# A change to a kernel

A Trainium2 kernel in Tile. Each change is traced through the code before it is run; then its result is given, and at the end why.

## The inputs

From the reference program:

~~~python
D_MODEL = 1024
BATCH = 1
SEQ = 256
DEPTH = 2
N_MEM = 256
N_MIXERS = 2
D_MIX = D_MODEL
XA_HEADS = 4
XA_HEAD_DIM = D_MODEL // 16
D_XA = XA_HEADS * XA_HEAD_DIM
D_TOK = D_MIX - D_XA
CONV_WIDTH = 3
ML_HEADS = 4
ML_HEAD_DIM = D_TOK // ML_HEADS
ML_CHUNK = 64
QK_CONV_WIDTH = 4
D_FF = 256 * int(math.ceil(8 * D_MODEL / 3 / 256))
LN_EPS = 1e-5
DEEPNORM_ALPHA = (2.0 * DEPTH) ** 0.25
DEEPNORM_BETA = (8.0 * DEPTH) ** -0.25
N_CONV_LAYERS = (DEPTH + 1) // 2
N_MLSTM_LAYERS = DEPTH // 2
D_IN_CONV = 3 * D_TOK + D_XA
D_IN_MLSTM = 4 * D_TOK + 2 * ML_HEADS + D_XA
kernel_name = "hybrid_shortconv_mlstm_memxattn_macaron_deepnorm"
_drawn_inputs = setup_inputs
def setup_inputs(seed: int = 0) -> dict:
    key = jax.random.key(seed)
    ks = jax.random.split(key, 20)
    nrm = jax.random.normal
    f32 = jnp.float32
    x = nrm(ks[0], (BATCH, SEQ, D_MODEL), f32)
    mem = nrm(ks[1], (BATCH, N_MEM, D_MODEL), f32)
    ln_g = 1.0 + 0.02 * nrm(ks[2], (DEPTH, 3, D_MODEL), f32)
    ln_b = 0.02 * nrm(ks[3], (DEPTH, 3, D_MODEL), f32)
    ffn_w_gate = nrm(ks[4], (DEPTH, 2, D_MODEL, D_FF), f32) * D_MODEL ** -0.5
    ffn_w_up = nrm(ks[5], (DEPTH, 2, D_MODEL, D_FF), f32) * D_MODEL ** -0.5
    ffn_w_down = nrm(ks[6], (DEPTH, 2, D_FF, D_MODEL), f32) * (D_FF ** -0.5 * DEEPNORM_BETA)
    w_kv_mem = nrm(ks[7], (DEPTH, D_MODEL, 2 * D_XA), f32) * D_MODEL ** -0.5
    w_out = nrm(ks[8], (DEPTH, D_MIX, D_MODEL), f32) * (D_MIX ** -0.5 * DEEPNORM_BETA)
    w_in_conv = nrm(ks[9], (N_CONV_LAYERS, D_MODEL, D_IN_CONV), f32) * D_MODEL ** -0.5
    conv_w = nrm(ks[10], (N_CONV_LAYERS, CONV_WIDTH, D_TOK), f32) * CONV_WIDTH ** -0.5
    w_in_mlstm = nrm(ks[11], (N_MLSTM_LAYERS, D_MODEL, D_IN_MLSTM), f32) * D_MODEL ** -0.5
    w_in_mlstm = w_in_mlstm.at[:, :, 4 * D_TOK:4 * D_TOK + 2 * ML_HEADS].multiply(0.1)
    b_i = 0.1 * nrm(ks[12], (N_MLSTM_LAYERS, ML_HEADS), f32)
    b_f = jnp.linspace(3.0, 6.0, ML_HEADS, dtype=f32) + 0.1 * nrm(ks[13], (N_MLSTM_LAYERS, ML_HEADS), f32)
    b_gates = jnp.concatenate([b_i, b_f], -1)
    qk_conv_w = nrm(ks[14], (N_MLSTM_LAYERS, QK_CONV_WIDTH, 2 * D_TOK), f32) * QK_CONV_WIDTH ** -0.5
    head_norm_g = 1.0 + 0.02 * nrm(ks[15], (N_MLSTM_LAYERS, ML_HEADS, ML_HEAD_DIM), f32)
    return {"x": x, "mem": mem, "ln_g": ln_g, "ln_b": ln_b,
            "ffn_w_gate": ffn_w_gate, "ffn_w_up": ffn_w_up, "ffn_w_down": ffn_w_down,
            "w_kv_mem": w_kv_mem, "w_out": w_out,
            "w_in_conv": w_in_conv, "conv_w": conv_w,
            "w_in_mlstm": w_in_mlstm, "b_gates": b_gates,
            "qk_conv_w": qk_conv_w, "head_norm_g": head_norm_g}
def setup_inputs(seed=0):
    import zlib
    import numpy as np
    out = dict(_drawn_inputs(seed))
    spreads = {}
    factors = {}
    for name, (base, spread) in spreads.items():
        noise = np.random.default_rng([zlib.crc32(name.encode()), seed]).standard_normal(out[name].shape)
        drawn = base * np.exp(spread * noise) if base else spread * noise
        out[name] = __import__('jax').numpy.asarray(drawn.astype(out[name].dtype))
    for name, factor in factors.items():
        out[name] = (out[name] * factor).astype(out[name].dtype)
    return out
~~~

## The kernel

This version passes the check below.

~~~python
from contextlib import ExitStack
import concourse.bass as bass
import concourse.tile as tile
from concourse import mybir
from concourse.masks import make_identity
from concourse._compat import with_exitstack
F32 = mybir.dt.float32
F32R = mybir.dt.float32r
AF = mybir.ActivationFunctionType
ALU = mybir.AluOpType
AX = mybir.AxisListType
P = 128
T = 256
D = 1024
KC = D // P
DFF = 2816
NG = DFF // 256
DTOK = 768
DH = 192
NH = 4
ALPHA = 4.0 ** 0.25
EPS = 1e-5
TAIL = 3
SPLIT = 1024
WARM = 16
@with_exitstack
def trunk(ctx: ExitStack, tc: tile.TileContext, d, out):
    nc = tc.nc
    pe, act, dve, pool = nc.tensor, nc.scalar, nc.vector, nc.gpsimd
    consts = ctx.enter_context(tc.tile_pool(name="consts", bufs=1))
    rawp = ctx.enter_context(tc.tile_pool(name="rawp", bufs=3))
    wp = ctx.enter_context(tc.tile_pool(name="wp", bufs=5))
    actp = ctx.enter_context(tc.tile_pool(name="actp", bufs=2))
    hp = ctx.enter_context(tc.tile_pool(name="hp", bufs=5))
    zp = ctx.enter_context(tc.tile_pool(name="zp", bufs=2))
    lnp = ctx.enter_context(tc.tile_pool(name="lnp", bufs=1))
    tp = ctx.enter_context(tc.tile_pool(name="tp", bufs=8))
    sp = ctx.enter_context(tc.tile_pool(name="sp", bufs=3))
    psy = ctx.enter_context(tc.tile_pool(name="psy", bufs=4, space=bass.MemoryType.PSUM))
    psm = ctx.enter_context(tc.tile_pool(name="psm", bufs=4, space=bass.MemoryType.PSUM))
    def ybank(name):
        return psy.tile([P, 512], F32, tag="y", name=name)
    def mbank(name):
        return psm.tile([P, 512], F32, tag="mm", name=name)
    def tmp(name):
        return tp.tile([P, 512], F32, tag="t", name=name)
    pieces = []
    def downs_after(g, xs):
        if g < max(xs, 1) or g > NG - TAIL:
            return []
        return list(range(g)) if g == xs else [g - 1]
    def ffn_pieces(l, j, xs):
        for g in range(NG):
            for kh in range(2):
                pieces.append((("gu", l, j, g, kh), d["wgu"][l, j, g, kh], 2048))
            for q in downs_after(g, xs):
                pieces.append((("wd", l, j, q), d["wd"][l, j, q], 2048))
        for g in range(NG - TAIL, NG):
            pieces.append((("wd", l, j, g), d["wd"][l, j, g], 2048))
    ffn_pieces(0, 0, 0)
    pieces.append((("mem",), d["memT"], 2048))
    for q in range(4):
        pieces.append((("kv", q), d["wkv"][q], 2048))
    for i in range(10):
        pieces.append((("wc", i), d["wconv"][i], 2048))
    for i in range(4):
        pieces.append((("wo", 0, i), d["wout"][0, i], 2048))
    ffn_pieces(0, 1, 2)
    ffn_pieces(1, 0, 2)
    for i in range(4):
        pieces.append((("wop", i), d["wop"][i], 1552))
    order = [("wm", 0), ("wv", 0, 0), ("wv", 0, 1)] + [("wm", i) for i in (1, 4, 2, 5, 3, 6)]
    for key in order + [("wv", 1, 0), ("wv", 1, 1)]:
        src = d["wm"][key[1]] if key[0] == "wm" else d["wv"][key[1], key[2]]
        pieces.append((key, src, 2048 if key[0] == "wm" else 1536))
    for i in range(4):
        pieces.append((("wo", 1, i), d["wout"][1, i], 2048))
    ffn_pieces(1, 1, 2)
    state = {"next": 0, "used": 0}
    made = {}
    def split(raw, h, l):
        act.activation(h, raw, AF.Copy)
        dve.tensor_sub(l, raw, h.bitcast(F32))
    def new_act(name):
        return actp.tile([P, KC, 2, T], F32R, tag="a", name=name)
    def split_act(raw, a, k0, n):
        split(raw.rearrange("p (k t) -> p k t", k=n), a[:, k0:k0 + n, 0], a[:, k0:k0 + n, 1])
    def trace_piece(first=False):
        n = state["next"]
        if n >= len(pieces):
            return
        key, src, width = pieces[n]
        raw = rawp.tile([P, 2048], F32, tag="raw", name=f"raw{n}")
        state["next"] = n + 1
        if key == ("mem",):
            nc.sync.dma_start(raw, src)
            made[key] = new_act("memT")
            for q in range(2):
                split_act(raw[:, 1024 * q:1024 * q + 1024], made[key], 4 * q, 4)
            return
        h = wp.tile([P, 2048], F32R, tag="wh", name=f"wh{n}")
        l = wp.tile([P, 2048], F32R, tag="wl", name=f"wl{n}")
        made[key] = (h, l)
        if first:
            return raw, src, h, l
        if n >= 6:
            nc.sync.dma_start(raw[:, :width], src)
        for c in range(0, width, SPLIT):
            s = slice(c, min(c + SPLIT, width))
            if n < 6:
                nc.sync.dma_start(raw[:, s], src[:, s])
            split(raw[:, s], h[:, s], l[:, s])
    def get(*key):
        while state["next"] < len(pieces) and state["next"] <= state["used"] + 1:
            trace_piece()
        assert pieces[state["used"]][0] == key, (pieces[state["used"]][0], key)
        state["used"] += 1
        return made.pop(key)
    warm = consts.tile([P, 256], F32R, name="warm")
    dve.memset(warm.bitcast(F32), 0.0)
    act.activation(warm[:, :1], warm[:, :1].bitcast(F32), AF.Silu)
    wb = mbank("warm")
    for _ in range(WARM):
        pe.matmul(wb[:, :256], warm[:, :P], warm, start=True, stop=True)
    x_raw = [zp.tile([P, D], F32, tag="z", name=f"xraw{q}") for q in range(2)]
    x0 = new_act("x0")
    first = [trace_piece(first=True) for _ in range(2)]
    for k in range(KC):
        xr = x_raw[k // 4][:, (k % 4) * T:(k % 4) * T + T]
        nc.sync.dma_start(xr, d["xT"][:, k * T:(k + 1) * T])
        raw, src, h, l = first[k // 4]
        s = slice((k % 4) * 512, (k % 4) * 512 + 512)
        nc.sync.dma_start(raw[:, s], src[:, s])
        split_act(xr, x0, k, 1)
        split(raw[:, s], h[:, s], l[:, s])
    cur = {"x": x0}
    ident = consts.tile([P, P], F32, name="ident")
    make_identity(nc, ident)
    xnat = consts.tile([P, 2, D], F32, name="xnat")
    cw = consts.tile([P, 6, 3], F32, name="cw")
    qcw = consts.tile([P, 12, 4], F32, name="qcw")
    bg = consts.tile([P, 8], F32, name="bg")
    mhalf = consts.tile([P, NH], F32, name="mhalf")
    pool.memset(mhalf, -0.5)
    def mm3(o, a, b, start, stop):
        ah, al = a
        bh, bl = b
        pe.matmul(o, ah, bh, start=start, stop=False)
        pe.matmul(o, ah, bl, start=False, stop=False)
        pe.matmul(o, al, bh, start=False, stop=stop)
    def mmw(bank, w, a, start, stop):
        pe.matmul(bank, w[0], a.rearrange("p c t -> p (c t)"), start=start, stop=False)
        pe.matmul(bank[:, :T], w[1], a[:, 0], start=False, stop=stop)
    def comb(o, bank):
        act.activation(o, bank[:, T:], AF.Copy)
        dve.tensor_add(o, o, bank[:, :T])
    def tsl(t):
        return slice(t * P, (t + 1) * P)
    def xpart(k, t):
        return cur["x"][:, k, 0, tsl(t)], cur["x"][:, k, 1, tsl(t)]
    def load_ln(i):
        gb = lnp.tile([P, 2, D], F32, tag="gb", name=f"gb{i}")
        nc.sync.dma_start(gb, bass.AP(tensor=d["lngb"].tensor, offset=d["lngb"].offset + i * 2 * D,
                                      ap=[[0, P], [1, 2 * D]]))
        return gb
    def rstd_of(var, n, name):
        v = sp.tile([P, n], F32, tag="ve", name=name + "v")
        dve.tensor_scalar(v, var, EPS, None, op0=ALU.add)
        r = sp.tile([P, n], F32, tag="rs", name=name + "r")
        pool.tensor_tensor(r, v, mhalf[:, :n], op=ALU.pow)
        return r
    lns = {}
    def ln_half(i, t, h, y):
        if h == 0:
            lns[i, t] = (zp.tile([P, D], F32, tag="z", name=f"z{i}_{t}"),
                         sp.tile([P, 2, 6], F32, tag="st", name=f"st{i}_{t}"))
        z, st = lns[i, t]
        s = slice(512 * h, 512 * h + 512)
        dve.scalar_tensor_tensor(z[:, s], xnat[:, t, s], ALPHA, y, op0=ALU.mult, op1=ALU.add)
        dve.bn_stats(st[:, h, :], z[:, s])
    def ln_finish(i, t, gb, nx):
        z, st = lns.pop((i, t))
        mv = sp.tile([P, 2], F32, tag="mv", name=f"mv{i}_{t}")
        dve.bn_aggr(mv, st)
        r = rstd_of(mv[:, 1:2], 1, f"ln{i}_{t}")
        for h in range(2):
            s = slice(512 * h, 512 * h + 512)
            dve.scalar_tensor_tensor(z[:, s], z[:, s], mv[:, 0:1], gb[:, 0, s],
                                     op0=ALU.subtract, op1=ALU.mult)
            dve.scalar_tensor_tensor(xnat[:, t, s], z[:, s], r, gb[:, 1, s],
                                     op0=ALU.mult, op1=ALU.add)
            if nx is None:
                (nc.sync if h == 0 else nc.scalar).dma_start(out[tsl(t), s], xnat[:, t, s])
        def transposes():
            for h in range(2):
                b = mbank(f"xt{i}_{t}_{h}")
                for c in range(4):
                    k = 4 * h + c
                    pe.transpose(b[:, c * P:(c + 1) * P], xnat[:, t, k * P:(k + 1) * P], ident)
                to_parts(nx, 4 * h, 4, t, b)
        return transposes
    def norm_both(i, gb, nx, tail):
        tr = None
        for t in range(2):
            tail(t)
            tr = ln_finish(i, t, gb, nx)
            if t == 0 and nx is not None:
                tr()
        cur["x"], cur["pending"] = nx, tr
    def pending():
        cur.pop("pending")()
    def to_parts(a, k0, n, t, bank):
        bv = bank[:, :n * P].rearrange("p (c t) -> p c t", c=n)
        hh = a[:, k0:k0 + n, 0, tsl(t)]
        act.activation(hh, bv, AF.Copy)
        dve.tensor_sub(a[:, k0:k0 + n, 1, tsl(t)], bv, hh.bitcast(F32))
    def ffn(l, j, xs_groups, i, last=False):
        hT = {}
        y = {}
        def new_h(g):
            hT[g] = hp.tile([P, 2, 2, T], F32R, tag="h", name=f"h{l}{j}_{g}")
        def gu_ws(g, outer=False):
            w = [get("gu", l, j, g, 0), get("gu", l, j, g, 1)]
            new_h(g)
            banks = {}
            def mm(fc, m, k):
                if k == 0:
                    bank = ybank if outer and g == 0 else mbank
                    banks[fc, m] = bank(f"gu{l}{j}_{g}_{fc}{m}")
                c0 = (k % 4) * 512 + m * 256 + fc * P
                wk = w[k // 4]
                mmw(banks[fc, m], (wk[0][:, c0:c0 + P], wk[1][:, c0:c0 + P]), cur["x"][:, k],
                    k == 0, k == KC - 1)
            if outer:
                for k in range(KC):
                    for fc in range(2):
                        for m in range(2):
                            mm(fc, m, k)
            for fc in range(2):
                t_ = tmp(f"s{l}{j}_{g}_{fc}")
                for m in range(2):
                    if not outer:
                        for k in range(KC):
                            mm(fc, m, k)
                    comb(t_[:, m * 256:(m + 1) * 256], banks[fc, m])
                    if m == 0:
                        act.activation(t_[:, :256], t_[:, :256], AF.Silu)
                dve.scalar_tensor_tensor(t_[:, 256:], t_[:, :256], 0.5, t_[:, 256:],
                                         op0=ALU.mult, op1=ALU.mult)
                hh = hT[g][:, 0, fc, :]
                act.activation(hh, t_[:, 256:], AF.Copy)
                dve.tensor_sub(hT[g][:, 1, fc, :], t_[:, 256:], hh.bitcast(F32))
        xsw = {}
        def gu_xs(g, t, mid=None):
            if t == 0:
                xsw[g] = [get("gu", l, j, g, 0), get("gu", l, j, g, 1)]
                new_h(g)
            w = xsw[g]
            b = mbank(f"gx{l}{j}_{g}_{t}")
            for k in range(KC):
                wk = w[k // 4]
                s = slice((k % 4) * 512, (k % 4) * 512 + 512)
                mm3(b, xpart(k, t), (wk[0][:, s], wk[1][:, s]), k == 0, k == KC - 1)
                if k == 5 and mid:
                    mid()
            t_ = tmp(f"sx{l}{j}_{g}_{t}")
            act.activation(t_[:, :256], b[:, :256], AF.Silu)
            dve.scalar_tensor_tensor(t_[:, 256:], t_[:, :256], 0.5, b[:, 256:],
                                     op0=ALU.mult, op1=ALU.mult)
            def rest():
                hx(g, t, t_)
            return rest
        def hx(g, t, t_):
            tb = mbank(f"hx{l}{j}_{g}_{t}")
            for fc in range(2):
                pe.transpose(tb[:, fc * P:(fc + 1) * P], t_[:, 256 + fc * P:256 + (fc + 1) * P], ident)
            tv = tb[:, :256].rearrange("p (c t) -> p c t", c=2)
            hh = hT[g][:, 0, :, tsl(t)]
            act.activation(hh, tv, AF.Copy)
            dve.tensor_sub(hT[g][:, 1, :, tsl(t)], tv, hh.bitcast(F32))
        def down(g, t, hs, w):
            for fc in range(2):
                a = (hT[g][:, 0, fc, tsl(t)], hT[g][:, 1, fc, tsl(t)])
                for h in hs:
                    if (t, h) not in y:
                        y[t, h] = ybank(f"y{l}{j}_{t}{h}")
                    s = slice(fc * D + 512 * h, fc * D + 512 * h + 512)
                    mm3(y[t, h], a, (w[0][:, s], w[1][:, s]), g == 0 and fc == 0,
                        g == NG - 1 and fc == 1)
        late = []
        for t in range(2):
            for g in range(xs_groups):
                late.append(gu_xs(g, t, pending if (t, g) == (0, xs_groups - 1) else None))
                if len(late) > 1:
                    late.pop(0)()
        for g in range(NG):
            if g == 2:
                if i == 0:
                    late_loads()
                gb = load_ln(i)
            if g >= xs_groups:
                gu_ws(g, outer=(l, j) == (0, 0) and g < 2)
                while late:
                    late.pop(0)()
            for q in downs_after(g, xs_groups):
                w = get("wd", l, j, q)
                for t in range(2):
                    down(q, t, (0, 1), w)
        nx = None if last else new_act(f"x{i}")
        ws = {g: get("wd", l, j, g) for g in range(NG - TAIL, NG)}
        def tail(t):
            for h in range(2):
                for g in range(NG - TAIL, NG):
                    down(g, t, (h,), ws[g])
                ln_half(i, t, h, y[t, h])
        norm_both(i, gb, nx, tail)
    kvs = {}
    def mem_kv(mem):
        w = [get("kv", q) for q in range(4)]
        for l in range(2):
            kvs[l] = (consts.tile([P, 2, T], F32, name=f"kT{l}"), consts.tile([P, 2, T], F32, name=f"vm{l}"))
        for c in range(4):
            b = mbank(f"kb{c}")
            for k in range(KC):
                s = slice((k % 2) * D + c * P, (k % 2) * D + (c + 1) * P)
                wk = w[k // 2]
                mmw(b, (wk[0][:, s], wk[1][:, s]), mem[:, k], k == 0, k == KC - 1)
            comb(kvs[c // 2][0][:, c % 2], b)
        pending()
        for c in range(2):
            b = mbank(f"vb{c}")
            for k in range(KC):
                s = slice((k % 2) * D + 512, (k % 2) * D + 1024)
                wk = w[k // 2]
                mm3(b, (mem[:, k, 0, tsl(c)], mem[:, k, 1, tsl(c)]), (wk[0][:, s], wk[1][:, s]),
                    k == 0, k == KC - 1)
            for l in range(2):
                act.activation(kvs[l][1][:, c], b[:, l * 256:(l + 1) * 256], AF.Copy)
    def proj_direct(w, name, use, mid=None):
        b = mbank(name)
        for c in range(2):
            if c and mid:
                mid()
            o = b[:, c * T:(c + 1) * T]
            for k in range(KC):
                s = slice(k * 256 + c * P, k * 256 + (c + 1) * P)
                a = cur["x"][:, k]
                pe.matmul(o, w[0][:, s], a[:, 0], start=k == 0, stop=False)
                pe.matmul(o, w[0][:, s], a[:, 1], start=False, stop=False)
                pe.matmul(o, w[1][:, s], a[:, 0], start=False, stop=k == KC - 1)
            use(c, o)
    def proj_ws(w, name, use, mid=None):
        for c in range(2):
            if c and mid:
                mid()
            b = mbank(f"{name}_{c}")
            for k in range(KC):
                s = slice(k * 256 + c * P, k * 256 + (c + 1) * P)
                mmw(b, (w[0][:, s], w[1][:, s]), cur["x"][:, k], k == 0, k == KC - 1)
            use(c, b)
    def proj_to(o, w, name):
        proj_ws(w, name, lambda c, b: comb(o[:, c * T:(c + 1) * T], b))
    class Xattn:
        def __init__(self, l, w, mix, mid=None):
            self.l, self.mix = l, mix
            self.kT, self.v = kvs[l]
            self.qT = tmp(f"xqT{l}")
            self.p = {}
            def use(c, b):
                o = self.qT[:, c * T:(c + 1) * T]
                act.activation(o, b[:, T:], AF.Copy, scale=0.125)
                dve.scalar_tensor_tensor(o, b[:, :T], 0.125, o, op0=ALU.mult, op1=ALU.add)
            proj_ws(w, f"xq{l}", use, mid)
        def scores(self, c):
            sc = [ybank(f"sc{self.l}_{c}{e}") for e in range(2)]
            for t in range(2):
                for e in range(2):
                    r = slice(64 * e, 64 * e + 64)
                    pe.matmul(sc[e][:, t * 256:(t + 1) * 256],
                              self.qT[r, c * 256 + t * P:c * 256 + (t + 1) * P],
                              self.kT[r, c, :], start=True, stop=True)
            for e in range(2):
                n = f"{self.l}_{c}{e}"
                b = sc[e]
                nm = sp.tile([P, 2], F32, tag="nm", name="nm" + n)
                dve.tensor_reduce(nm, b.rearrange("p (t m) -> p t m", t=2), axis=AX.X, op=ALU.max,
                                  negate=True)
                p = tmp("p" + n)
                sm = sp.tile([P, 2], F32, tag="sm", name="sm" + n)
                for t in range(2):
                    act.activation(p[:, t * 256:(t + 1) * 256], b[:, t * 256:(t + 1) * 256], AF.Exp,
                                   bias=nm[:, t:t + 1], accum_out=sm[:, t:t + 1])
                ri = sp.tile([P, 2], F32, tag="ri", name="ri" + n)
                dve.reciprocal(ri, sm)
                for t in range(2):
                    dve.tensor_scalar_mul(p[:, t * 256:(t + 1) * 256], p[:, t * 256:(t + 1) * 256],
                                          ri[:, t:t + 1])
                self.p[c, e] = p
        def turn(self, c):
            for e in range(2):
                n = f"{self.l}_{c}{e}"
                p = self.p[c, e]
                tb = mbank("pT" + n)
                for mc in range(2):
                    for t in range(2):
                        pe.transpose(tb[:, mc * 256 + t * P:mc * 256 + (t + 1) * P],
                                     p[:, t * 256 + mc * P:t * 256 + (mc + 1) * P], ident)
                act.activation(p, tb, AF.Copy)
        def values(self, c):
            ob = ybank(f"xo{self.l}_{c}")
            for e in range(2):
                p = self.p.pop((c, e))
                h0 = (2 * c + e) * 64
                for mc in range(2):
                    pe.matmul(ob[64 * e:64 * e + 64, :256], self.v[:, mc, h0:h0 + 64],
                              p[:, mc * 256:(mc + 1) * 256], start=mc == 0, stop=mc == 1)
            hh = self.mix[:, 6 + c, 0]
            act.activation(hh, ob[:, :256], AF.Copy)
            dve.tensor_sub(self.mix[:, 6 + c, 1], ob[:, :256], hh.bitcast(F32))
    ORDER = [6, 7, 0, 1, 2, 3, 4, 5]
    class OutProj:
        def __init__(self, l, mix, i):
            self.l, self.mix, self.i = l, mix, i
            self.y, self.ws = {}, {}
        def part(self, q, t, hs):
            w = self.ws[q]
            for c in range(2):
                k = ORDER[2 * q + c]
                for h in hs:
                    if (t, h) not in self.y:
                        self.y[t, h] = ybank(f"yo{self.l}_{t}{h}")
                    s = slice(c * D + 512 * h, c * D + 512 * h + 512)
                    mm3(self.y[t, h], (self.mix[:, k, 0, tsl(t)], self.mix[:, k, 1, tsl(t)]),
                        (w[0][:, s], w[1][:, s]), q == 0 and c == 0, q == 3 and c == 1)
        def head(self, q=0):
            self.ws[q] = get("wo", self.l, q)
            for t in range(2):
                self.part(q, t, (0, 1))
        def rest(self, gb):
            first = len(self.ws)
            for q in range(first, 4):
                self.ws[q] = get("wo", self.l, q)
            nx = new_act(f"x{self.i}")
            def tail(t):
                for h in range(2):
                    for q in range(first, 4):
                        self.part(q, t, (h,))
                    ln_half(self.i, t, h, self.y[t, h])
            norm_both(self.i, gb, nx, tail)
    def conv_mixer(mix, between):
        for i in range(3):
            cg = tmp(f"cgs{i}")
            proj_to(cg, get("wc", 1 + 3 * i), f"cg{i}")
            between[i]()
            tt = tmp(f"ct{i}")
            proj_to(tt, get("wc", 2 + 3 * i), f"cx{i}")
            dve.tensor_mul(tt, cg, tt)
            r = tmp(f"cr{i}")
            for c in range(2):
                o = c * 256
                w = [cw[:, 2 * i + c, q:q + 1] for q in range(3)]
                act.activation(r[:, o:o + 256], tt[:, o:o + 256], AF.Copy, scale=w[2])
                for q, sh in ((0, 2), (1, 1)):
                    dve.scalar_tensor_tensor(r[:, o + sh:o + 256], tt[:, o:o + 256 - sh], w[q],
                                             r[:, o + sh:o + 256], op0=ALU.mult, op1=ALU.add)
            bt = tmp(f"cb{i}")
            proj_to(bt, get("wc", 3 + 3 * i), f"cb{i}")
            dve.tensor_mul(r, r, bt)
            rv = r.rearrange("p (c t) -> p c t", c=2)
            hh = mix[:, 2 * i:2 * i + 2, 0]
            act.activation(hh, rv, AF.Copy)
            dve.tensor_sub(mix[:, 2 * i:2 * i + 2, 1], rv, hh.bitcast(F32))
    lo, hi, al = slice(0, 64), slice(64, 128), slice(0, 128)
    HP = [((0, al), (1, lo)), ((1, hi), (2, al)), ((3, al), (4, lo)), ((4, hi), (5, al))]
    def mlstm_mixer(mix, i):
        hnb = rawp.tile([P, 2048], F32, tag="raw", name="hnb")
        nc.sync.dma_start(hnb[:, :DTOK], bass.AP(tensor=d["hng"].tensor, offset=d["hng"].offset,
                                                 ap=[[0, P], [1, DTOK]]))
        w = [get("wop", q) for q in range(4)]
        gn = sp.tile([P, 2, 8], F32, tag="gn", name="gn", bufs=1)
        ogs = None
        for t in range(2):
            banks = [ybank(f"op{t}{h}") for h in range(2)]
            for k in range(KC):
                for h in range(2):
                    n = 392 if h else 384
                    s = slice((k % 2) * 776 + 384 * h, (k % 2) * 776 + 384 * h + n)
                    mm3(banks[h][:, :n], xpart(k, t), (w[k // 2][0][:, s], w[k // 2][1][:, s]),
                        k == 0, k == KC - 1)
                if (t, k) == (0, 6):
                    pending()
            if ogs is None:
                ogt = lnp.tile([P, 2, D], F32, tag="gb", name="og").rearrange("p t c -> p (t c)")
                ogs = [ogt[:, q * DTOK:(q + 1) * DTOK] for q in range(2)]
            dve.tensor_add(gn[:, t], banks[1][:, 384:392], bg)
            for h in range(2):
                act.activation(ogs[t][:, 384 * h:384 * h + 384], banks[h][:, :384], AF.Sigmoid)
            pool.tensor_mul(ogs[t], ogs[t], hnb[:, :DTOK])
        rows = [zp.tile([P, D], F32, tag="z", name=f"rows{q}").rearrange("p (n t) -> p n t", n=4)
                for q in range(2)]
        pool.memset(rows[1][:NH, 2, :], 1.0)
        li, f, e, u = [rows[0][:NH, n, :] for n in range(4)]
        lf, tt, aa, mm_ = [rows[1][:NH, n, :] for n in range(4)]
        decays = rawp.tile([P, 2048], F32, tag="raw", name="decays")
        E = [decays[:, h * 384:(h + 1) * 384] for h in range(4)]
        def gate_rows():
            b = mbank("grows")
            for t in range(2):
                for m in range(2):
                    pe.transpose(b[:NH, m * T + t * P:m * T + (t + 1) * P], gn[:, t, 4 * m:4 * m + 4], ident)
            act.activation(rows[0][:NH, 0:2, :], b[:NH].rearrange("p (m t) -> p m t", m=2), AF.Copy)
            dve.scalar_tensor_tensor(tt, f, -1.0, f, op0=ALU.mult, op1=ALU.min)
            act.activation(e, tt, AF.Exp)
            dve.tensor_scalar(u, e, 1.0, None, op0=ALU.add)
            act.activation(lf, u, AF.Ln)
            dve.scalar_tensor_tensor(e, u, -1.0, e, op0=ALU.add, op1=ALU.subtract)
            dve.reciprocal(u, u)
            dve.tensor_mul(e, e, u)
            dve.scalar_tensor_tensor(tt, f, 0.0, e, op0=ALU.min, op1=ALU.add)
            dve.tensor_sub(lf, tt, lf)
            dve.tensor_tensor_scan(f, aa, lf, 0.0, op0=ALU.mult, op1=ALU.add)
            dve.tensor_sub(aa, li, f)
            dve.tensor_tensor_scan(tt, aa, aa, 0.0, op0=ALU.max, op1=ALU.max)
            dve.tensor_scalar(e, tt, -1.0, None, op0=ALU.mult)
            dve.tensor_sub(mm_, e, f)
        cols = sp.tile([P, 2, 8], F32, tag="cols", name="cols", bufs=1)
        ecol = sp.tile([P, 2, NH], F32, tag="ecol", name="ecol", bufs=1)
        def columns():
            cb = mbank("cols")
            for t in range(2):
                pe.transpose(cb[:, 8 * t:8 * t + NH], aa[:, tsl(t)], ident[:NH, :NH])
                pe.transpose(cb[:, 8 * t + NH:8 * t + 8], mm_[:, tsl(t)], ident[:NH, :NH])
            dve.tensor_copy(cols.rearrange("p t c -> p (t c)"), cb[:, :16])
            act.activation(ecol, cols[:, :, NH:], AF.Exp)
        def decay(h0):
            nb = mbank(f"negm{h0}")
            for h in (h0, h0 + 1):
                o = nb[:, (h - h0) * T:(h - h0) * T + T]
                pe.matmul(o, ident[:NH, h:h + 1].to_broadcast([NH, P]), e, start=True, stop=True)
                Et = E[h]
                for t in range(2):
                    dve.tensor_add(Et[:, 256 * t:256 * t + P], o[:, tsl(t)], mask)
                    act.activation(Et[:, 256 * t:256 * t + P], Et[:, 256 * t:256 * t + P], AF.Exp,
                                   bias=cols[:, t, h:h + 1])
                act.activation(Et[:, P:256], o[:, P:], AF.Exp, bias=cols[:, 0, h:h + 1])
        qk = [hp.tile([P, 2, 2, T], F32, tag="h", name=f"qk{n}") for n in range(3)]
        def qk_piece(which, i, mid=None):
            r = tmp(f"qr{which}{i}")
            def use(c, b):
                o = c * 256
                w = [qcw[:, 6 * which + 2 * i + c, q:q + 1] for q in range(4)]
                act.activation(r[:, o:o + 256], b, AF.Copy, scale=w[3])
                for q, sh in ((0, 3), (1, 2), (2, 1)):
                    dve.scalar_tensor_tensor(r[:, o + sh:o + 256], b[:, :256 - sh], w[q],
                                             r[:, o + sh:o + 256], op0=ALU.mult, op1=ALU.add)
            proj_direct(get("wm", (1 if which else 4) + i), f"qkp{which}{i}", use, mid)
            return lambda: act.activation(qk[i][:, which].rearrange("p c t -> p (c t)"), r, AF.Silu)
        def qkc(c, which, r, s):
            return qk[c // 2][r, which, c % 2, s]
        def mscores(h):
            b = ybank(f"ms{h}")
            for s in range(2):
                o = b[:, 0:256] if s == 0 else b[:, 256:384]
                ts_ = slice(0, 256) if s == 0 else slice(P, 256)
                for n, (c, r) in enumerate(HP[h]):
                    pe.matmul(o, qkc(c, 1, r, tsl(s)), qkc(c, 0, r, ts_), start=n == 0, stop=n == 1)
            dve.scalar_tensor_tensor(E[h][:, :384], b[:, :384], DH ** -0.5, E[h][:, :384],
                                     op0=ALU.mult, op1=ALU.mult)
        hts = {}
        def numer(t, a):
            if a == 0:
                hts[t] = zp.tile([P, DTOK], F32, tag="z", name=f"ht{t}")
            ht = hts[t]
            n = f"{t}{a}"
            r = sp.tile([P, 2], F32, tag="dn", name="dn" + n)
            st = sp.tile([P, 2, 6], F32, tag="hst", name="hst" + n)
            mv = sp.tile([P, 2, 2], F32, tag="hmv", name="hmv" + n)
            b = mbank("num" + n)
            bv = b[:, :386].rearrange("p (a e) -> p a e", a=2)
            for c in range(2):
                h = 2 * a + c
                for s in range(t + 1):
                    lhs = E[h][:, 256:384] if s == 1 else E[h][:, tsl(t)]
                    pe.matmul(bv[:, c, :], lhs, v1[s][:, h, :], start=s == 0, stop=s == t)
            dve.tensor_copy(r, bv[:, :, DH])
            dve.scalar_tensor_tensor(r, r, -1.0, r, op0=ALU.mult, op1=ALU.max)
            dve.tensor_tensor(r, r, ecol[:, t, 2 * a:2 * a + 2], op=ALU.max)
            dve.reciprocal(r, r)
            dve.tensor_tensor(ht[:, 384 * a:384 * a + 384].rearrange("p (a e) -> p a e", a=2),
                              bv[:, :, :DH], r[:, :, None].to_broadcast([P, 2, DH]), op=ALU.mult)
            for c in range(2):
                h = 2 * a + c
                dve.bn_stats(st[:, c, :], ht[:, DH * h:DH * h + DH])
                dve.bn_aggr(mv[:, c, :], st[:, c, :])
            rs = rstd_of(mv[:, :, 1], 2, "hn" + n)
            for c in range(2):
                s = slice(DH * (2 * a + c), DH * (2 * a + c) + DH)
                dve.tensor_scalar(ht[:, s], ht[:, s], mv[:, c, 0:1], rs[:, c:c + 1],
                                  op0=ALU.subtract, op1=ALU.mult)
            s = slice(384 * a, 384 * a + 384)
            dve.tensor_mul(ogs[t][:, s], ogs[t][:, s], ht[:, s])
        v1 = [hp.tile([P, NH, DH + 1], F32, tag="h", name=f"v1_{t}") for t in range(2)]
        for t in range(2):
            pool.memset(v1[t][:, :, DH:], 1.0)
        vw = {}
        def values(h, t):
            if t == 0:
                vw[h] = [get("wv", h, q) for q in range(2)]
            b = ybank(f"v{t}{h}")
            for k in range(KC):
                w = vw[h][k // 4]
                s = slice((k % 4) * 384, (k % 4) * 384 + 384)
                mm3(b[:, :384], xpart(k, t), (w[0][:, s], w[1][:, s]), k == 0, k == KC - 1)
            act.activation(v1[t][:, 2 * h:2 * h + 2, :DH], b[:, :384].rearrange("p (a e) -> p a e", a=2),
                           AF.Copy)
        def tokens(t, h):
            b = mbank(f"tk{t}{h}")
            for c in range(3):
                pe.transpose(b[:, c * P:(c + 1) * P], ogs[t][:, (3 * h + c) * P:(3 * h + c + 1) * P],
                             ident)
            to_parts(mix, 3 * h, 3, t, b)
        xa = Xattn(1, get("wm", 0), mix, gate_rows)
        values(0, 0)
        values(0, 1)
        late = [qk_piece(1, 0, lambda: xa.scores(0))]
        xa.scores(1)
        columns()
        def first():
            decay(0)
        late.append(qk_piece(0, 0, first))
        decay(2)
        for f_ in late:
            f_()
        qk_piece(1, 1)()
        xa.turn(0)
        qk_piece(0, 1, lambda: (xa.values(0), xa.turn(1)))()
        qk_piece(1, 2, lambda: mscores(0))()
        xa.values(1)
        qk_piece(0, 2, lambda: mscores(1))()
        values(1, 0)
        values(1, 1)
        mscores(2)
        mscores(3)
        numer(0, 0)
        numer(1, 0)
        o = OutProj(1, mix, i)
        o.head(0)
        numer(0, 1)
        tokens(0, 0)
        numer(1, 1)
        tokens(1, 0)
        o.head(1)
        tokens(0, 1)
        tokens(1, 1)
        o.rest(load_ln(i))
    def late_loads():
        nc.sync.dma_start(xnat, d["xnat"])
        nc.sync.dma_start(cw, d["cw"])
        nc.sync.dma_start(qcw, d["qcw"])
        nc.sync.dma_start(bg, bass.AP(tensor=d["bg"].tensor, offset=d["bg"].offset, ap=[[0, P], [1, 8]]))
    mask = consts.tile([P, P], F32, name="mask")
    pool.memset(mask, 0.0)
    pool.affine_select(out=mask, in_=mask, pattern=[[1, P]], compare_op=ALU.is_ge, fill=-1e30,
                       base=0, channel_multiplier=-1)
    ffn(0, 0, 0, 0)
    mem = get("mem")
    mem_kv(mem)
    mix = new_act("mix0")
    xa = Xattn(0, get("wc", 0), mix)
    gb = load_ln(1)
    def scores():
        xa.scores(0)
        xa.scores(1)
    def values(c):
        xa.turn(c)
        xa.values(c)
    conv_mixer(mix, [scores, lambda: values(0), lambda: values(1)])
    o = OutProj(0, mix, 1)
    o.head()
    o.rest(gb)
    ffn(0, 1, 2, 2)
    ffn(1, 0, 2, 3)
    mlstm_mixer(new_act("mix1"), 4)
    ffn(1, 1, 2, 5, last=True)
def _layouts(i):
    import numpy as np
    c = np.ascontiguousarray
    a = {}
    def colmajor(w, width):
        n = w.shape[1] // width
        return c(w.reshape(KC, P, n, width).transpose(2, 1, 0, 3).reshape(n, P, KC * width))
    a["xT"] = c(i["x"][0].T.reshape(KC, P, T).transpose(1, 0, 2).reshape(P, KC * T))
    a["memT"] = c(i["mem"][0].T.reshape(KC, P, T).transpose(1, 0, 2).reshape(P, KC * T))
    a["xnat"] = c(i["x"][0].reshape(2, P, D).transpose(1, 0, 2))
    a["lngb"] = c(np.stack([i["ln_g"], i["ln_b"]], axis=2).reshape(6, 2, D))
    g = np.stack([i["ffn_w_gate"], i["ffn_w_up"]], axis=3)
    g = g.reshape(2, 2, 2, 4, P, 2, NG, 256)
    a["wgu"] = c(g.transpose(0, 1, 6, 2, 4, 3, 5, 7).reshape(2, 2, NG, 2, P, 2048))
    a["wd"] = c(i["ffn_w_down"].reshape(2, 2, NG, 2, P, D).transpose(0, 1, 2, 4, 3, 5)
                .reshape(2, 2, NG, P, 2048))
    a["wkv"] = c(i["w_kv_mem"].reshape(2, 4, 2, P, 2, 256).transpose(1, 3, 2, 4, 0, 5).reshape(4, P, 2048))
    a["wout"] = c(i["w_out"].reshape(2, KC, P, D)[:, [6, 7, 0, 1, 2, 3, 4, 5]]
                  .reshape(2, 4, 2, P, D).transpose(0, 1, 3, 2, 4).reshape(2, 4, P, 2048))
    wc = colmajor(i["w_in_conv"][0], 256)
    a["wconv"] = c(wc[[9, 3, 6, 0, 4, 7, 1, 5, 8, 2]])
    wm = i["w_in_mlstm"][0]
    a["wop"] = c(wm[:, 2304:3080].reshape(4, 2, P, 776).transpose(0, 2, 1, 3).reshape(4, P, 1552))
    a["wv"] = c(wm[:, 1536:2304].reshape(2, 4, P, 2, 384).transpose(3, 0, 2, 1, 4).reshape(2, 2, P, 1536))
    qk = colmajor(c(wm[:, :1536]), 256)
    xq = colmajor(c(wm[:, 3080:3336]), 256)
    a["wm"] = c(np.concatenate([xq, qk[3:6], qk[0:3]], axis=0))
    a["cw"] = c(i["conv_w"][0].reshape(3, 6, P).transpose(2, 1, 0))
    a["qcw"] = c(i["qk_conv_w"][0].reshape(4, 12, P).transpose(2, 1, 0))
    a["bg"] = c(i["b_gates"][0].reshape(8))
    a["hng"] = c(i["head_norm_g"][0].reshape(DTOK))
    return a
def kernel(**inputs):
    import numpy as np
    import concourse.bacc as bacc
    from concourse.bass_utils import run_bass_kernel_spmd
    arrays = _layouts({k: np.asarray(v) for k, v in inputs.items()})
    nc = bacc.Bacc("TRN2", target_bir_lowering=False, num_devices=1)
    d = {k: nc.dram_tensor(f"in_{k}", v.shape, mybir.dt.from_np(v.dtype), kind="ExternalInput").ap()
         for k, v in arrays.items()}
    out = nc.dram_tensor("out", (T, D), F32, kind="ExternalOutput").ap()
    with tile.TileContext(nc) as tc:
        trunk(tc, d, out)
    r = run_bass_kernel_spmd(nc, [{f"in_{k}": v for k, v in arrays.items()}], core_ids=[0])
    return r.results[0]["out"].reshape(1, T, D)
~~~

## The check

Each version is built for the chip and then run in the instruction-level simulator with its race detector on. The run must end, and the outputs must be finite and agree with the reference within bounds. A version can fail by a data race, a semaphore race, a deadlock, NaN or inf, wrong values, a read of memory that it has not written, or a refusal by the build. The simulator fills memory that was never written with NaN and refuses most reads of bytes that still belong to an earlier tile. Tile gives a tile its slot at its first write; tiles of one tag take their slots in the order in which the code first writes them, while other ready work may be reordered; a deadlock over slots is found when the kernel is built.

## Change 1, to the kernel above

~~~diff
--- before.py
+++ after.py
@@ -69,8 +69,9 @@
     ffn_pieces(1, 0, 2)
     for i in range(4):
         pieces.append((("wop", i), d["wop"][i], 1552))
-    order = [("wm", 0), ("wv", 0, 0), ("wv", 0, 1)] + [("wm", i) for i in (1, 4, 2, 5, 3, 6)]
-    for key in order + [("wv", 1, 0), ("wv", 1, 1)]:
+    order = [("wm", 0), ("wv", 0, 0), ("wv", 0, 1)] + [("wm", i) for i in (1, 4, 2, 5)]
+    order += [("wv", 1, 0), ("wv", 1, 1), ("wm", 3), ("wm", 6)]
+    for key in order:
         src = d["wm"][key[1]] if key[0] == "wm" else d["wv"][key[1], key[2]]
         pieces.append((key, src, 2048 if key[0] == "wm" else 1536))
     for i in range(4):
@@ -148,9 +149,10 @@
         pe.matmul(o, ah, bh, start=start, stop=False)
         pe.matmul(o, ah, bl, start=False, stop=False)
         pe.matmul(o, al, bh, start=False, stop=stop)
-    def mmw(bank, w, a, start, stop):
-        pe.matmul(bank, w[0], a.rearrange("p c t -> p (c t)"), start=start, stop=False)
-        pe.matmul(bank[:, :T], w[1], a[:, 0], start=False, stop=stop)
+    def mmw(bank, w, a, k):
+        for part in ((0, 1), (1, 0))[k % 2]:
+            o, b = (bank[:, :T], a[:, 0]) if part else (bank, a.rearrange("p c t -> p (c t)"))
+            pe.matmul(o, w[part], b, start=(k, part) == (0, 0), stop=(k, part) == (KC - 1, 0))
     def comb(o, bank):
         act.activation(o, bank[:, T:], AF.Copy)
         dve.tensor_add(o, o, bank[:, :T])
@@ -229,8 +231,7 @@
                     banks[fc, m] = bank(f"gu{l}{j}_{g}_{fc}{m}")
                 c0 = (k % 4) * 512 + m * 256 + fc * P
                 wk = w[k // 4]
-                mmw(banks[fc, m], (wk[0][:, c0:c0 + P], wk[1][:, c0:c0 + P]), cur["x"][:, k],
-                    k == 0, k == KC - 1)
+                mmw(banks[fc, m], (wk[0][:, c0:c0 + P], wk[1][:, c0:c0 + P]), cur["x"][:, k], k)
             if outer:
                 for k in range(KC):
                     for fc in range(2):
@@ -324,7 +325,7 @@
             for k in range(KC):
                 s = slice((k % 2) * D + c * P, (k % 2) * D + (c + 1) * P)
                 wk = w[k // 2]
-                mmw(b, (wk[0][:, s], wk[1][:, s]), mem[:, k], k == 0, k == KC - 1)
+                mmw(b, (wk[0][:, s], wk[1][:, s]), mem[:, k], k)
             comb(kvs[c // 2][0][:, c % 2], b)
         pending()
         for c in range(2):
@@ -337,11 +338,10 @@
             for l in range(2):
                 act.activation(kvs[l][1][:, c], b[:, l * 256:(l + 1) * 256], AF.Copy)
     def proj_direct(w, name, use, mid=None):
-        b = mbank(name)
         for c in range(2):
             if c and mid:
                 mid()
-            o = b[:, c * T:(c + 1) * T]
+            o = mbank(f"{name}_{c}")[:, :T]
             for k in range(KC):
                 s = slice(k * 256 + c * P, k * 256 + (c + 1) * P)
                 a = cur["x"][:, k]
@@ -356,7 +356,7 @@
             b = mbank(f"{name}_{c}")
             for k in range(KC):
                 s = slice(k * 256 + c * P, k * 256 + (c + 1) * P)
-                mmw(b, (w[0][:, s], w[1][:, s]), cur["x"][:, k], k == 0, k == KC - 1)
+                mmw(b, (w[0][:, s], w[1][:, s]), cur["x"][:, k], k)
             use(c, b)
     def proj_to(o, w, name):
         proj_ws(w, name, lambda c, b: comb(o[:, c * T:(c + 1) * T], b))
@@ -514,10 +514,10 @@
             dve.tensor_scalar(u, e, 1.0, None, op0=ALU.add)
             act.activation(lf, u, AF.Ln)
             dve.scalar_tensor_tensor(e, u, -1.0, e, op0=ALU.add, op1=ALU.subtract)
-            dve.reciprocal(u, u)
+            act.activation(u, lf, AF.Exp, scale=-1.0)
+            dve.scalar_tensor_tensor(tt, f, 0.0, lf, op0=ALU.min, op1=ALU.subtract)
             dve.tensor_mul(e, e, u)
-            dve.scalar_tensor_tensor(tt, f, 0.0, e, op0=ALU.min, op1=ALU.add)
-            dve.tensor_sub(lf, tt, lf)
+            dve.tensor_add(lf, tt, e)
             dve.tensor_tensor_scan(f, aa, lf, 0.0, op0=ALU.mult, op1=ALU.add)
             dve.tensor_sub(aa, li, f)
             dve.tensor_tensor_scan(tt, aa, aa, 0.0, op0=ALU.max, op1=ALU.max)
@@ -542,7 +542,8 @@
                     dve.tensor_add(Et[:, 256 * t:256 * t + P], o[:, tsl(t)], mask)
                     act.activation(Et[:, 256 * t:256 * t + P], Et[:, 256 * t:256 * t + P], AF.Exp,
                                    bias=cols[:, t, h:h + 1])
-                act.activation(Et[:, P:256], o[:, P:], AF.Exp, bias=cols[:, 0, h:h + 1])
+                last = act.activation(Et[:, P:256], o[:, P:], AF.Exp, bias=cols[:, 0, h:h + 1])
+            return last.ins
         qk = [hp.tile([P, 2, 2, T], F32, tag="h", name=f"qk{n}") for n in range(3)]
         def qk_piece(which, i, mid=None):
             r = tmp(f"qr{which}{i}")
@@ -566,13 +567,10 @@
                     pe.matmul(o, qkc(c, 1, r, tsl(s)), qkc(c, 0, r, ts_), start=n == 0, stop=n == 1)
             dve.scalar_tensor_tensor(E[h][:, :384], b[:, :384], DH ** -0.5, E[h][:, :384],
                                      op0=ALU.mult, op1=ALU.mult)
-        hts = {}
         def numer(t, a):
-            if a == 0:
-                hts[t] = zp.tile([P, DTOK], F32, tag="z", name=f"ht{t}")
-            ht = hts[t]
             n = f"{t}{a}"
             r = sp.tile([P, 2], F32, tag="dn", name="dn" + n)
+            v = sp.tile([P, 2], F32, tag="dv", name="dv" + n)
             st = sp.tile([P, 2, 6], F32, tag="hst", name="hst" + n)
             mv = sp.tile([P, 2, 2], F32, tag="hmv", name="hmv" + n)
             b = mbank("num" + n)
@@ -582,23 +580,20 @@
                 for s in range(t + 1):
                     lhs = E[h][:, 256:384] if s == 1 else E[h][:, tsl(t)]
                     pe.matmul(bv[:, c, :], lhs, v1[s][:, h, :], start=s == 0, stop=s == t)
+            for c in range(2):
+                dve.bn_stats(st[:, c, :], bv[:, c, :DH])
+                dve.bn_aggr(mv[:, c, :], st[:, c, :])
             dve.tensor_copy(r, bv[:, :, DH])
             dve.scalar_tensor_tensor(r, r, -1.0, r, op0=ALU.mult, op1=ALU.max)
             dve.tensor_tensor(r, r, ecol[:, t, 2 * a:2 * a + 2], op=ALU.max)
-            dve.reciprocal(r, r)
-            dve.tensor_tensor(ht[:, 384 * a:384 * a + 384].rearrange("p (a e) -> p a e", a=2),
-                              bv[:, :, :DH], r[:, :, None].to_broadcast([P, 2, DH]), op=ALU.mult)
+            dve.scalar_tensor_tensor(v, r, EPS, r, op0=ALU.mult, op1=ALU.mult)
+            dve.tensor_add(v, v, mv[:, :, 1])
+            pool.tensor_tensor(r, v, mhalf[:, :2], op=ALU.pow)
             for c in range(2):
-                h = 2 * a + c
-                dve.bn_stats(st[:, c, :], ht[:, DH * h:DH * h + DH])
-                dve.bn_aggr(mv[:, c, :], st[:, c, :])
-            rs = rstd_of(mv[:, :, 1], 2, "hn" + n)
-            for c in range(2):
-                s = slice(DH * (2 * a + c), DH * (2 * a + c) + DH)
-                dve.tensor_scalar(ht[:, s], ht[:, s], mv[:, c, 0:1], rs[:, c:c + 1],
-                                  op0=ALU.subtract, op1=ALU.mult)
-            s = slice(384 * a, 384 * a + 384)
-            dve.tensor_mul(ogs[t][:, s], ogs[t][:, s], ht[:, s])
+                o = ogs[t][:, DH * (2 * a + c):DH * (2 * a + c) + DH]
+                dve.scalar_tensor_tensor(o, bv[:, c, :DH], mv[:, c, 0:1], o,
+                                         op0=ALU.subtract, op1=ALU.mult)
+                act.activation(o, o, AF.Copy, scale=r[:, c:c + 1])
         v1 = [hp.tile([P, NH, DH + 1], F32, tag="h", name=f"v1_{t}") for t in range(2)]
         for t in range(2):
             pool.memset(v1[t][:, :, DH:], 1.0)
@@ -622,34 +617,34 @@
         xa = Xattn(1, get("wm", 0), mix, gate_rows)
         values(0, 0)
         values(0, 1)
-        late = [qk_piece(1, 0, lambda: xa.scores(0))]
+        k0 = qk_piece(1, 0, lambda: xa.scores(0))
         xa.scores(1)
         columns()
-        def first():
-            decay(0)
-        late.append(qk_piece(0, 0, first))
-        decay(2)
-        for f_ in late:
-            f_()
-        qk_piece(1, 1)()
-        xa.turn(0)
-        qk_piece(0, 1, lambda: (xa.values(0), xa.turn(1)))()
-        qk_piece(1, 2, lambda: mscores(0))()
+        q0 = qk_piece(0, 0, lambda: decay(0))
+        with tc.issue_after(decay(2)):
+            k0()
+            q0()
+        k1 = qk_piece(1, 1, lambda: xa.turn(0))
+        k1()
+        mscores(0)
+        qk_piece(0, 1, lambda: xa.values(0))()
+        xa.turn(1)
+        values(1, 0)
         xa.values(1)
-        qk_piece(0, 2, lambda: mscores(1))()
-        values(1, 0)
+        mscores(1)
         values(1, 1)
+        numer(0, 0)
+        qk_piece(1, 2, lambda: numer(1, 0))()
+        qk_piece(0, 2)()
+        o = OutProj(1, mix, i)
+        tokens(0, 0)
+        tokens(1, 0)
+        o.head(0)
         mscores(2)
         mscores(3)
-        numer(0, 0)
-        numer(1, 0)
-        o = OutProj(1, mix, i)
-        o.head(0)
+        o.head(1)
         numer(0, 1)
-        tokens(0, 0)
         numer(1, 1)
-        tokens(1, 0)
-        o.head(1)
         tokens(0, 1)
         tokens(1, 1)
         o.rest(load_ln(i))
~~~

### Trace

1. Hunks in order.
 - `order`: the piece list puts `("wv",1,0)` and `("wv",1,1)` before `("wm",3)` and `("wm",6)`; touches tags raw, wh and wl.
 - `mmw`: takes `k`, alternates the order of its two matmuls, and moves the start and stop flags; one PSUM bank. Three call sites follow.
 - `proj_direct`: one `mbank` per column half instead of one shared bank; tag mm, 4 slots.
 - `gate_rows`: the reciprocal becomes `Exp` with scale -1; the sum is reordered over rows u, tt, lf.
 - `decay`: returns `last.ins`.
 - `numer`: drops the z-tag tile `ht`; statistics come from PSUM; new tile `v` with tag dv.
 - mlstm driver: new order of scores, values, numerators, tokens and output projection; adds `tc.issue_after`; touches tags y, mm, t and h.

2. Do the pieces come out in the order that `get` asserts? The list is now wm0, wv00, wv01, wm1, wm4, wm2, wm5, wv10, wv11, wm3, wm6, then wo. The calls are Xattn wm0; `values(0,0)` wv00 and wv01; `qk_piece(1,0)` wm1; `(0,0)` wm4; `(1,1)` wm2; `(0,1)` wm5; `values(1,0)` wv10 and wv11; `(1,2)` wm3; `(0,2)` wm6; `o.head(0)` wo 0. They match. Between `values(1,0)` and `values(1,1)` no `get` runs, so at most wv10, wv11 and one prefetched piece are held of 5 slots.

3. `mmw`, k = 0: `(0, 1)`, so part 0 writes all 512 columns with start=True and part 1 adds to columns 0..255. For k = 1 part 1 goes first and then part 0, neither with a flag. For k = 7 the order is (1, 0), and stop falls on part 0, the last one issued. The start matmul covers the whole bank first; the Trainium skill's PSUM page says that the first matmul of a group must clear the bits, and it does. `w[part]` pairs index 1 with `bank[:, :T], a[:, 0]`, as before. The sum is the same.

4. `proj_direct`: does the new bank shape suit its reader? `o` is `[P, 256]`; `use` reads `b` and `b[:, :256 - sh]`, all in range. Bank c = 0 is released by its own readers, traced before `mid()` runs, and bank c = 1 is taken after it. No mm tile stays open across later code: transposes, `nb`, `cb` and `num` banks are all consumed within the functions that take them. Four slots suffice.

5. `gate_rows`: lf = ln(1+e) and u = exp(-lf) = 1/(1+e); tt = min(f,0) - lf; lf = tt + e·u. The old form was min(f,0) + e·u - lf, which is identical apart from rounding. The old `u` is read by the correction line before the `Exp` overwrites it, and tracked dependencies order the two. The scan's `aa` row still holds the ones from `pool.memset(rows[1][:NH, 2, :], 1.0)`.

6. `issue_after(decay(2))`: `decay(2)` is traced before the block opens; inside it are two ACT Silu instructions. Do they close a cycle? The last Exp of `decay(2)` needs `o`, `cols` and E, none of which reads `qk[0]`, so the edge only delays. Whether the returned object carries `.ins` is not printed, and nothing suggests that it does not.

7. `numer`, the algebra: n/d normalised gives (n - mean)/sqrt(var + EPS·d²). `v = r*EPS*r`, then adds `mv[:, :, 1]`, and `r = v^-0.5`. This matches. The new `scalar_tensor_tensor(o, bv[:, c, :DH], mv[:, c, 0:1], o, ...)` has one PSUM tensor input and one SBUF tensor input, within the skill's limit of one PSUM tensor input for VectorE. The pool op reads only the SBUF tiles `v` and `mhalf`. Tag dv costs very little space.

8. Are E, v1 and qk ready when used? `mscores(0)` uses `HP[0]`, chunks 0 and 1, both in `qk[0]`, written by `k0` and `q0`. `mscores(1)` uses chunks 1 and 2, so `qk[1]`; `k1` and `qk_piece(0,1)` come before. `mscores(2)` and `mscores(3)` use chunks 3 to 5, with `qk[2]` filled by then. `numer(0,0)` and `numer(1,0)` need E[0], E[1] and heads 0 and 1 of v1, all written earlier.

9. Tag t, 8 slots: xqT1, qr10, p00, p01, p10, p11 and qr00 make 7, and qr11 is the eighth. Then qr01 takes the slot of xqT1, last read in `scores(1)`. The p tiles are freed by `values`. No wait points forward here.

10. Tag y, `bufs=4`, is next, since the order of its users moved. Does each `ybank` tile free its slot before a later one needs it? sc, xo, ms0, ms1 and the v banks are all consumed right where they are taken. Then comes `o.head(0)`:
 `for t in range(2): self.part(q, t, (0, 1))`
 with `if (t, h) not in self.y: self.y[t, h] = ybank(...)`. For t = 0, 1 and h = 0, 1 this first-writes yo1_00, yo1_01, yo1_10 and yo1_11: all 4 slots.

11. When are those four released? Their only readers are `ln_half(self.i, t, h, self.y[t, h])` in `rest`, after `self.part(q, t, (h,))` for q = 2, 3. `head(1)` also accumulates into all four.

12. The line after `o.head(0)` is `mscores(2)`, whose first line is `b = ybank(f"ms{h}")`, untouched by the diff. ms2 is the fifth y tile in first-write order with four live, so its slot must come from a yo1 bank. Before the change `mscores(2)` and `mscores(3)` stood ahead of `o.head(0)`, so this demand did not arise.

13. Could a yo1 bank be released without ms2? Its release needs `ln_half`, which needs the q = 2 and 3 parts. `ORDER` gives q = 2 chunks 2 and 3, and q = 3 chunks 4 and 5. Chunks 3 to 5 come from `tokens(t, 1)`, which transposes columns 384..767 of `ogs[t]`. `numer(t, 1)` rewrites those columns in place, from matmuls that read E[2] and E[3]. E[2] is written by the `scalar_tensor_tensor` of `mscores(2)`, which reads ms2. So ms2 waits for yo1, and yo1 waits for ms2.

14. Could reordering break the cycle? Tiles of one tag are first written in code order, so ms2 cannot take a slot ahead of the yo1 tiles, and a `ybank` cannot borrow from psm. The cycle holds on every schedule.

15. Weighing: the arithmetic, flags, piece order and operand rules check out. The one certain fault is the y-slot cycle between `o.head(0)` and `mscores(2)`, which should be found while the kernel is built. The `.ins` attribute is a minor unknown that would come earlier as a refusal. The forecast is a deadlock.

Verdict before the run: it deadlocks (chance of passing: 3 in 100).

### Result

The version deadlocked.

~~~text
DeadlockException: Deadlock detected!
Tile gb4_6815 (needed by I-6816, InstDMACopy from kernel.py::165) is waiting for a slot of tag 'gb' of pool 'lnp' (bufs=1); all of that tag's slots are held by og_5805.
Tile ms2_6715 (needed by I-6716, InstMatmult from kernel.py::567) is waiting for a slot of tag 'y' of pool 'psy' (bufs=4); all of that tag's slots are held by yo1_00_6687, yo1_01_6691, yo1_10_6701, yo1_11_6705.
Tile wh140_6974 (needed by I-6977, InstActivation from kernel.py::83) is waiting for a slot of tag 'wh' of pool 'wp' (bufs=5); all of that tag's slots are held by wh135_6728, wh136_6818, wh137_6826, wh138_6929, wh139_6937.
Tile raw142_7105 (needed by I-7108, InstDMACopy from kernel.py::108) is waiting for a slot of tag 'raw' of pool 'rawp' (bufs=3); all of that tag's slots are held by decays_5867, raw140_6973, raw141_6981.
If the tiles on a line above must be live at the same time, raise bufs= for their tag or give some of them another tag.
  line 721, in kernel: with tile.TileContext(nc) as tc:
~~~

## Trying a fix

Steps 10 to 13 found it: `ms2_6715` waits for tag 'y' (`bufs=4`), held by `yo1_00_6687`, `yo1_01_6691`, `yo1_10_6701` and `yo1_11_6705`. The repair must order both score banks ahead of `o.head(0)`, without restoring the old driver order.

~~~diff
--- before.py
+++ after.py
@@ -640,7 +640,7 @@
         tokens(0, 0)
         tokens(1, 0)
-        o.head(0)
         mscores(2)
         mscores(3)
+        o.head(0)
         o.head(1)
         numer(0, 1)
~~~

`ms2` and `ms3` now take y slots after short-lived banks and are released by their own `scalar_tensor_tensor`; then four yo1 tiles fill the tag, and no other `ybank` comes before `rest` releases them. `qk[2]` and E are ready earlier. The gb, wh and raw waits lead back to the same cycle. The remaining risk is a numerical or race fault in the rewritten `numer`, `gate_rows` or `issue_after`, which the build stop hid; the recount finds none. Chance of passing: 90 in 100.

The patched version passed the check.

The run confirms that the new order builds and that the outputs agree; the patched version was not run on a chip. The patch cures the fault: the y-slot cycle no longer exists. It gives up one detail of the change, the place of `o.head(0)` ahead of the last two score calls. The two calls could equally stand directly after `qk_piece(0, 2)()`. No hunk of change 1 was tested alone. The sentence before the patch that the repair "must order both score banks ahead of `o.head(0)`" is too strict: taking `ms2` and `ms3` from another tag, such as the one that `mbank` uses, would also take them out of the cycle, though no run shown tries it.

## Why change 1 failed

The rule comes from the slot order: tiles of one tag take their slots in code order, so where held tiles fill every slot of a tag, a tile that must be consumed before any of them can be released has to be written ahead of the last of them, unless it or one of them takes another tag or `bufs=` is raised for the tag.

On a chip. The build stops while the instructions are being ordered, so no program exists and nothing reaches a chip.

The trace in hindsight. The forecast of a deadlock was right, and steps 10 to 13 decided it. Step 8 is false where it says that `mscores(1)` uses "chunks 1 and 2, so `qk[1]`": chunk 1 is in `qk[0]` and only chunk 2 is in `qk[1]`. Both are written before it, so its conclusion stands. The doubt over `.ins` in steps 6 and 15 is settled: the patched version keeps that line and builds.

To carry over. When a change of order leaves tiles live over code that writes later tiles of the same tag, count the slots of that tag. If the live tiles fill them all, check whether the next tile of the tag must be written before any of the live ones can be released.
